# A change to a kernel

A Trainium2 kernel in raw Bass. Each change is traced through the code before it is run; then its result is given, and at the end why.

## The inputs

From the reference program:

~~~python
D_MODEL = 1024
BATCH = 1
SEQ = 256
DEPTH = 2
D_MIX = D_MODEL
D_A = D_MIX // 4
H_A = 4
HD_A = D_A // H_A
CHUNK = 128
D_B = D_MIX // 2
H_B = 4
DH_B = D_B // (2 * H_B)
D_C = D_MIX // 4
G_C = 4
GD_C = D_C // G_C
POOL_WINDOWS = (2, 4, 8, 16)
D_IN = 2 * D_A + 3 * D_B + D_C
Q_BLOCK = 128
NUM_BUCKETS = 32
MAX_EXACT = NUM_BUCKETS // 2
MAX_DISTANCE = 128
D_FF = 2816
N_EXPERTS = 8
TOP_K = 2
D_FF_EXPERT = 3584
N_DENSE = (DEPTH + 1) // 2
N_MOE = DEPTH // 2
ALPHA = (2 * DEPTH) ** 0.25
BETA = (8 * DEPTH) ** -0.25
EPS = 1e-5
F32 = jnp.float32
BRANCH_W = D_MODEL // 2
N_BRANCH = 3
NSA_HEADS = 8
NSA_GROUPS = 2
NSA_HPG = NSA_HEADS // NSA_GROUPS
NSA_DH = BRANCH_W // NSA_HEADS
NSA_KV = NSA_GROUPS * NSA_DH
CMP_BLOCK = 32
CMP_STRIDE = 16
CMP_HIDDEN = 2 * NSA_DH
SEL_BLOCK = 64
SEL_TOPK = 8
WINDOW = 512
RET_HEADS = 4
RET_DV = BRANCH_W // RET_HEADS
RET_DK = RET_DV // 2
RET_CHUNK = 128
ROPE_BASE = 10000.0
CONV_CH = BRANCH_W
CONV_WIDTH = 31
REL_BUCKETS = 32
def setup_inputs(seed=0):
    out = dict(first_inputs(seed))
    for name, value in second_inputs(seed + 1).items():
        if name != "x":
            out[name + "_2"] = value
    return out
def setup_inputs(seed=0):
    import zlib
    import numpy as np
    out = dict(_drawn_inputs(seed))
    spreads = {}
    factors = {'gmlp_bs': 6.241,
     'diff_subln_g': 4.886,
     'cmp_pe_k_2': 3.604,
     'ret_gn_2': 2.932,
     'conv_b_2': 2.988,
     'conv_ln_b_2': 6.472}
    for name, (base, spread) in spreads.items():
        noise = np.random.default_rng([zlib.crc32(name.encode()), seed]).standard_normal(out[name].shape)
        drawn = base * np.exp(spread * noise) if base else spread * noise
        out[name] = jnp.asarray(drawn.astype(out[name].dtype))
    for name, factor in factors.items():
        out[name] = (out[name] * factor).astype(out[name].dtype)
    return out
~~~

## The kernel

This version passes the check below. Parts that the changes do not touch are left out, as marked.

~~~python
import math
import numpy as np
import concourse.bass as bass
from concourse import mybir
from contextlib import ExitStack
F32 = mybir.dt.float32
F32R = mybir.dt.float32r
I32 = mybir.dt.int32
U32 = mybir.dt.uint32
ALU = mybir.AluOpType
ACT = mybir.ActivationFunctionType
AX = mybir.AxisListType
P = 128
SEQ, D = 256, 1024
TB = SEQ // P
KC = D // P
DEPTH = 2
HEADS1, DH1 = 4, 64
D_FF, N_EXP, D_FFE = 2816, 8, 3584
# ... lines 20 to 23 left out
N_CMP = SEQ // CMP_STRIDE - CMP_BLOCK // CMP_STRIDE + 1
# ... lines 25 to 37 left out
CAP, FEW = P, P // 2
# ... lines 39 to 45 left out
FF_PARTS = [[(c, min(512, D_FF - c)) for c in range(a, min(a + 1536, D_FF), 512)] for a in (0, 1536)]
FF2_PARTS = [[(c, 512) for c in range(a, a + 2048, 512)] for a in (0, 2048)]
MOE_TILES = D_FFE // 512
# ... lines 49 to 89 left out
class Ring:
    def __init__(self, count, spans):
        self.slot, self.free, self.loads, self.last = [], [], [], [-1] * len(spans)
        used = [0] * len(spans)
        for n in range(count):
            open_ = [(self.last[i], i, free) for i, of in enumerate(spans) for a, b, free in of if a <= n < b]
            last, i, free = min(open_)
# ... lines 97 to 110 left out
HIGH_PAIRS1 = sorted(range(HIGHS // 2), key=lambda i: max(HIGH1.last[2 * i:2 * i + 2]))
# ... lines 112 to 114 left out
    def take(self, k=1):
        self.n += k
        return self.n - k
class Signals:
    def __init__(self, sem, suffix=""):
# ... lines 120 to 122 left out
        self.unit_done = sem("unit_done" + suffix)
# ... lines 124 to 131 left out
        self.gated = sem("gated" + suffix)
        self.picked = sem("picked" + suffix)
class Counts:
    def __init__(self):
        self.unit, self.split, self.tile, self.full = Tally(), Tally(), Tally(), Tally()
        self.aux, self.gated, self.picked, self.own = (Tally() for _ in range(4))
        self.turned, self.silu, self.back = Tally(), Tally(), Tally()
        self.raws, self.folded, self.few_turned = Tally(), Tally(), Tally()
        self.sums, self.summed = Tally(), Tally()
PARAMS1, PARAMS2, CMP2, TABLES2, FILLS = 1 + 9 * DEPTH, 4, 4, 4, 5
RING_FULL, CMP_LOAD_AT = UNITS - 1, 12
NORM_STAGE = [1, 2, 4, None, 5, 8, 9, 12, 13]
# ... lines 144 to 151 stand in the diff
def gathered_by(r):
    return [r + 1, r + 2] if r < N_EXP and gathers(r) else [r + 1] if gathers(r) else []
def place_of(r):
    return 1 if r < N_EXP and r % 2 == 1 else 0
# ... lines 156 to 179 left out
def wait(eng, sem, value):
    if not isinstance(value, int) or value > 0:
        eng.wait_ge(sem, value)
def build(nc, A, out):
    ctx = ExitStack()
    with ctx:
        def sb(name, shape, dt=F32, where=ctx):
            return where.enter_context(nc.sbuf_tensor(name, shape, dt))
# ... lines 188 to 191 left out
        def sem(name):
            return ctx.enter_context(nc.semaphore(name))
        units_, units_low = shared("units", [P, (UNITS + 1) * 1024])
        high_ = sb("high", [P, HIGHS * 1024], F32R)
        def part(v, i, cols=1024):
            return v[:, i * cols:(i + 1) * cols]
        ring, lows, highs = ([part(v, i) for i in range(n)]
# ... lines 199 to 204 left out
        zbuf, zparts = shared("zbuf", [P, 8192])
# ... lines 206 to 226 left out
        ident, triu, before, iota = (consts[:, i * P:(i + 1) * P] for i in range(4))
# ... lines 228 to 281 left out
        gathered_many = [act_t[i][:, 0:4, :].rearrange("p c (h n) -> p (c h) n", h=2) for i in range(2)]
        gathered_few = [params_parts[:, i * 1024:(i + 1) * 1024].rearrange("p (c n) -> p c n", n=P)
                        for i in range(2)]
        def gathered(r):
            if few(r):
                both = gathered_few[place_of(r)]
# ... lines 288 to 298 left out
        hs_e = gbuf[:, 0:1024].rearrange("p (i n) -> p i n", i=2)
        sel_t = zparts[:, 2 * 4096 - 512:2 * 4096 - 256].rearrange("p (b n) -> p b n", b=TB)
        gate = small[:, 60:61]
        hide_t = [zparts[:, i * 4096:i * 4096 + D_FFE].rearrange("p (c n) -> p c n", n=CAP) for i in range(2)]
        hide_few = [hide_t[0][:, :, i * FEW:(i + 1) * FEW] for i in range(2)]
        raw_few = zbuf[:, 4096:6144].rearrange("p (i m n) -> p i m n", i=2, m=2)
# ... lines 305 to 377 left out
        tiles = [ctx.enter_context(nc.psum_tensor(f"tile{i}", [P, 512], F32)) for i in range(4)]
        aux = [ctx.enter_context(nc.psum_tensor(f"aux{i}", [P, 512], F32)) for i in range(4)]
        rows = nc.dram_tensor("bias_rows", (HEADS1 + NSA_H, REACH), F32)
        S = Signals(sem)
# ... lines 382 to 414 left out
        silu_ready = sem("silu_ready")
        ye_high_ready = sem("ye_high_ready")
        ye_ready = sem("ye_ready")
        order_ready = sem("order_ready")
        raw_ready = sem("raw_ready")
        few_silu = sem("few_silu")
        few_high = sem("few_high")
        few_low = sem("few_low")
# ... lines 423 to 442 left out
        def slot(sig_, n):
# ... lines 444 to 447 left out
            where, raw, low = (RAW1, ring1, lows1) if sig_ is S else (RAW2, ring, lows)
# ... lines 449 to 479 left out
        def _(sp):
            C = Counts()
            def unit(sig_, dst, src, n=None):
                if n is None:
                    n = C.unit.take()
                wait(sp, sig_.unit_done, done_for_load(sig_, n))
                if sig_ is S and n == LENT1:
                    sp.wait_ge(S.aux_full, MIXED1)
                memory, _, loaded, _ = slot(sig_, n)
                sp.dma_start(dst(memory), src).then_inc(loaded, 16)
            def narrow(sig_, w, c0, width, after=None):
                for r0 in range(0, D, 256):
                    unit(sig_, lambda r: r[:, 0:2 * width].rearrange("p (c n) -> p c n", c=2),
                         w[r0:r0 + 256, c0:c0 + width].rearrange("(c p) n -> p c n", p=P))
                    if after:
                        after(C.unit.n - 1)
            def wide(sig_, w, first, rows_):
                for r0 in range(first, first + rows_, P):
                    unit(sig_, lambda r: r[:, :], w[r0:r0 + P, :])
            def hidden(sig_, parts, w1s, w2):
                for part in parts:
                    for c0, width in part:
                        for w1 in w1s:
                            narrow(sig_, w1, c0, width)
# ... lines 504 to 506 left out
                    return [A[n][0, e] for n in ("moe_w1", "moe_w3", "moe_w2")]
                return [A[n][0, bass.ds(e, 1)].rearrange("o k n -> (o k) n")
                        for n in ("moe_w1", "moe_w3", "moe_w2")]
# ... lines 510 to 516 stand in the diff
                        unit(S, lambda v: v.rearrange("p (c n) -> p c n", c=EXPERT_CHUNKS),
                             w[r0:r0 + EXPERT_CHUNKS * P, t * 512:(t + 1) * 512].rearrange(
                                 "(c p) n -> p c n", p=P), None if n is None else n + m)
                    else:
                        r0 = (m - 2 * MOE_TILES * TILE_UNITS) * EXPERT_ROWS * P
                        unit(S, lambda v: v.rearrange("p (c n) -> p c n", c=EXPERT_ROWS),
                             w2[r0:r0 + EXPERT_ROWS * P, :].rearrange("(c p) n -> p c n", p=P))
# ... lines 524 to 535 left out
            def multiplied(r):
                sp.wait_ge(S.unit_done, len(STREAM1) + (r + 1) * MOE_UNITS)
                sp.wait_ge(ye_ready, 2 * r + 1)
            def load_on(dst, src, sig_=params_loaded, scattered=False):
                sp.dma_start(dst, src, allow_slow_non_contiguous=scattered).then_inc(sig_, 16)
            def store_rows():
                sp.wait_ge(rows_ready, 1)
                for i, (first, heads) in enumerate(((0, HEADS1), (HEADS1, NSA_H))):
# ... lines 544 to 595 left out
            for l in range(DEPTH):
# ... lines 597 to 601 left out
                else:
# ... lines 603 to 607 left out
                    sp.wait_ge(S.unit_done, len(STREAM1) - len(OUT1) + 1)
# ... lines 609 to 634 left out
        def _(pe):
            C = Counts()
            SG = [S]
            freed = {}
            def unit():
                n = C.unit.take()
                pe.wait_ge(SG[0].low_ready, n + 1)
                low = slot(SG[0], n)[1]
                return high_slot(SG[0], n), halves(low) if expert_unit(SG[0], n) >= 0 else low
            def products(bank, lhs, high, low, start, stop):
                nc.tensor.matmul(bank, lhs[0], high, start=start, stop=False)
                nc.tensor.matmul(bank, lhs[0], low, start=False, stop=False)
                return nc.tensor.matmul(bank, lhs[1], high, start=False, stop=stop)
# ... lines 648 to 668 left out
            def evacuated_to(n):
                for k in range(max(0, C.aux.n - 4), n):
                    evacuated(k)
# ... lines 672 to 676 left out
            def by_unit(width, lhs, when=None):
                banks, chunks = {}, 2
                for k in range(KC // chunks):
                    high, low = (v[:, 0:chunks * width].rearrange("p (c n) -> p c n", c=chunks) for v in unit())
# ... lines 681 to 690 left out
                    mm.then_inc(SG[0].unit_done, 1)
# ... lines 692 to 698 left out
            def wide(units, lhs, between={}, first=0, tail=0, entry=None, early={}):
                banks, weights, both = sum_banks(), [], (0, 1)
# ... lines 701 to 703 left out
                turned = {}
# ... lines 705 to 707 left out
                for k, b, hs_ in order:
# ... lines 709 to 719 left out
                    high, low = weights[k]
# ... lines 721 to 728 left out
                    if b == TB - 1 and 1 in hs_:
                        mm.then_inc(SG[0].unit_done, 1)
# ... lines 731 to 765 left out
            def enter(src, stage, turned=False):
# ... lines 767 to 772 left out
                for b in range(TB):
                    bank = tile_bank()
                    for k in range(KC // chunks):
                        if b == 0:
                            weights.append([v[:, :].rearrange("p (c n) -> p c n", c=chunks) for v in unit()])
                        high, low = weights[k]
# ... lines 779 to 783 left out
                        if b == TB - 1:
                            mm.then_inc(SG[0].unit_done, 1)
# ... lines 786 to 791 left out
            def hidden_layer(src, stage, parts, matrices, turn_hidden, hid_t, last_tail, early):
                enter(src, stage, True)
                entered = True
                for part in parts:
# ... lines 796 to 802 left out
                    turned = C.aux.n
# ... lines 804 to 822 left out
            for l in range(DEPTH):
                t0 = C.tile.n
# ... lines 825 to 841 left out
                wait(pe, S.tile_evac, t0 + 4)
# ... lines 843 to 859 left out
                def pool_means(g2):
                    wait(pe, S.tile_evac, t0 + 10)
# ... lines 862 to 900 left out
                def turned(u):
# ... lines 902 to 904 left out
                def values(u):
                    b, h = divmod(u, HEADS1)
                    wait(pe, S.tile_evac, t0 + 8)
# ... lines 908 to 931 left out
                if l == 0:
                    def turn_hidden(t, width):
                        pe.wait_ge(S.gated, C.gated.take() + 1)
# ... lines 935 to 938 left out
                else:
# ... lines 940 to 952 left out
                    second, bank = aux_bank(), aux_bank()
# ... lines 954 to 969 left out
                    def gather(parts, chosen, width):
                        pe.wait_ge(S.picked, C.picked.take() + 1)
                        for j in range(4):
                            bank = aux_bank()
                            for i in range(2):
                                at, steps = slice((2 * j + i) * P, (2 * j + i + 1) * P), TB * len(parts)
# ... lines 976 to 981 left out
                    def turn_gates(e):
                        bank = aux_bank()
                        for b in range(TB):
                            nc.tensor.transpose(bank[:, b * P:(b + 1) * P], sel[e][:, b, :], ident)
                        for b in range(TB):
                            mm = nc.tensor.matmul(bank[:, SEQ:SEQ + 1], sel_g[e][:, b, :], ones[:, 0:1],
                                                  start=(b == 0), stop=(b == TB - 1))
                        mm.then_inc(S.aux_full, 1)
                    def scatter():
                        for b in range(TB):
                            for h in range(2):
                                bank, at = aux_bank(), slice(h * 512, (h + 1) * 512)
                                nc.tensor.matmul(bank[:, :], sel_t[:, b, :], ye_high[:, at], start=True, stop=False)
                                nc.tensor.matmul(bank[:, :], sel_t[:, b, :], ye_low[:, at], start=False,
                                                 stop=True).then_inc(SG[0].aux_full, 1)
                    def turn_hidden_e(t):
# ... lines 998 to 1004 stand in the diff
                                at = m * 4 * FEW + c * FEW
# ... lines 1006 to 1011 stand in the diff
                            for c in range(EXPERT_CHUNKS):
                                at = slice((c % 2) * 512, (c % 2 + 1) * 512)
                                at_k = EXPERT_CHUNKS * k + c
                                nc.tensor.matmul(bank[:, :], both[:, at_k, :], high[:, c // 2, at],
                                                 start=at_k == 0, stop=False)
# ... lines 1017 to 1026 stand in the diff
                                at_k = EXPERT_CHUNKS * k + c
                                mm = products(bank[:, :], [part[:, at_k, :] for part in xg_t],
                                              high[:, c // 2, at], low[:, c // 2, at],
                                              at_k == 0, at_k == KC - 1)
                            mm.then_inc(S.unit_done, 1)
# ... lines 1032 to 1054 stand in the diff
                                pe.wait_ge(few_low, lows + MOE_TILES)
                            high, low = unit()
                            for h in range(2):
                                at = slice(h * 512, (h + 1) * 512)
                                for c in range(EXPERT_ROWS):
                                    chunk = EXPERT_ROWS * k + c
                                    both_h = hide_t[0][:, chunk, :]
                                    nc.tensor.matmul(tiles[2 + h][:, :], both_h, high[:, c, at],
                                                     start=chunk == 0, stop=False)
                                    mm = nc.tensor.matmul(tiles[2 + h][:, :], both_h, low[:, c, at],
                                                          start=False, stop=chunk == D_FFE // P - 1)
                                if k == BACK_UNITS - 1 and h == 0:
                                    mm.then_inc(S.tile_full, 1)
                            mm.then_inc(S.unit_done, 1)
                    def expert(r, _):
                        if few(r):
# ... lines 1071 to 1088 stand in the diff
                            if k == GATHER_AT and gathers(r):
# ... lines 1090 to 1095 stand in the diff
                                evacuated_to(turned + 1)
                            high, low = unit()
                            for h in range(2):
                                at = slice(h * 512, (h + 1) * 512)
                                for c in range(EXPERT_ROWS):
                                    chunk = EXPERT_ROWS * k + c
                                    mm = products(tiles[2 + h][:, :], [part[:, chunk, :] for part in hide_t],
                                                  high[:, c, at], low[:, c, at],
                                                  chunk == 0, chunk == D_FFE // P - 1)
                                if k == BACK_UNITS - 1 and h == 0:
                                    mm.then_inc(S.tile_full, 1)
                            mm.then_inc(S.unit_done, 1)
# ... lines 1108 to 1113 left out
            scatter()
            keep_busy(9)
            for l in range(DEPTH):
                t0 = C.tile.n
                def evicted(t):
                    pe.wait_ge(S2.tile_evac, t0 + 2 * (ORDER2.index(t) + 1))
# ... lines 1120 to 1155 left out
                def score_parts(dst, h, b, keys_twice, keys_low):
                    both = q_s[:, h, b * P:(b + 1) * P]
# ... lines 1158 to 1207 left out
                def turned(u):
# ... lines 1209 to 1316 left out
                def turn_hidden2(t, width):
                    pe.wait_ge(gated2, C.gated.take() + 1)
# ... lines 1319 to 1324 left out
        def _(act):
            C = Counts()
            SG = [S]
            def load(dst, src, sig_):
                act.dma_start(dst, src).then_inc(sig_, 16)
            def ahead(limit):
                while C.split.n < limit:
# ... lines 1332 to 1336 left out
                    wait(act, SG[0].unit_done, done_for_high(SG[0], n))
# ... lines 1338 to 1342 left out
            def used(units, lead=HIGHS - 1):
                C.unit.take(units)
                if expert_unit(SG[0], C.unit.n - 1) >= 0:
                    lead = EXPERT_LEAD
                ahead(min(C.unit.n + lead, END[0]))
            def evac(dst, closes, func=ACT.Copy, width=512, scale=1.0, also=None, units=None):
                n = C.tile.take()
                if closes:
                    act.wait_ge(SG[0].unit_done, C.unit.n if units is None else units)
# ... lines 1352 to 1355 left out
                nc.scalar.activation(dst, tiles[n % 4][:, 0:width], func, scale=scale).then_inc(SG[0].tile_evac, 1)
            def high_of(dst, k):
                p, n, m = dst.shape
                act.wait_ge(SG[0].aux_full, k + 1)
                C.turned.take()
                nc.scalar.activation(dst, aux[k % 4][0:p, 0:n * m].rearrange("p (n m) -> p n m", n=n),
                                     ACT.Copy).then_inc(SG[0].turned_high, 1)
# ... lines 1363 to 1419 left out
            STREAM, END = [STREAM1], [len(STREAM1)]
# ... lines 1421 to 1423 left out
            for l in range(DEPTH):
# ... lines 1425 to 1448 left out
                if l == 0:
                    highs_entered(True, 1)
                    tiles_, done = sum(map(len, FF_PARTS)), 0
                    for part in FF_PARTS:
                        back = sum(width for _, width in part) // P
                        for t, (_, width) in enumerate(part):
                            evac_tile(lambda b: hs[:, t % 2, b, 0:width], ACT.Silu, width)
                            evac_tile(lambda b: hu[:, t % 2, b, 0:width], ACT.Copy, width)
                            if t > 0:
                                done += 1
                                highs_of(hid1_t[0][:, 4 * (t - 1):4 * t, :], turned_at["hidden", done], 1)
                        used(2)
                        done += 1
                        highs_of(hid1_t[0][:, 4 * t:4 * t + width // P, :], turned_at["hidden", done], 1)
                        used(back - 2, SEAM1 if part is FF_PARTS[-1] else HIGHS - 1)
                else:
# ... lines 1465 to 1474 left out
                    act.wait_ge(S.unit_done, len(STREAM1))
                    for b in range(TB):
                        nc.scalar.activation(x_high[:, b, :], x[:, b, :], ACT.Copy).then_inc(x_high_ready, 1)
                    def highs_gathered(experts):
                        for j in range(4):
                            n = C.aux.take()
                            act.wait_ge(S.aux_full, n + 1)
                            for r in experts:
# ... lines 1483 to 1495 stand in the diff
                    def high_few(t, n):
                        act.wait_ge(S.aux_evac[n % 4], n // 4 + 1)
                        nc.scalar.activation(hide_few[0][:, 4 * t:4 * t + 4, :], prod_few[:, t % 2, :, :],
                                             ACT.Copy).then_inc(few_high, 1)
# ... lines 1500 to 1521 stand in the diff
                        back_high()
                    def back_high():
                        for h in range(2):
                            if h == 0:
                                act.wait_ge(S.tile_full, C.full.take() + 1)
                            else:
                                act.wait_ge(S.unit_done, C.unit.n)
                            nc.scalar.activation(ye_high[:, h * 512:(h + 1) * 512], tiles[2 + h][:, :], ACT.Copy,
                                                 scale=gate).then_inc(ye_high_ready, 1)
                    def expert(r, _):
# ... lines 1532 to 1551 stand in the diff
                        used(BACK_UNITS - GATHER_AT)
                        back_high()
                    C.aux.n = AUX1
                    highs_gathered([0])
# ... lines 1556 to 1559 left out
            for l in range(DEPTH):
# ... lines 1561 to 1580 left out
                for k, (dst, h) in enumerate(((hidc[:, :], hidp[:, 0, 0:2 * N_CMP]), (
# ... lines 1582 to 1597 left out
                act.wait_ge(S2.turned_high, C.turned.n)
# ... lines 1599 to 1606 left out
                for u in range(UNITS2):
# ... lines 1608 to 1615 left out
                    if u == UNITS2 - 1:
                        act.wait_ge(S2.tile_evac, C.tile.n)
                        nc.scalar.activation(z[:, 5, :, :], z[:, 5, :, :], ACT.Silu).then_inc(swish_ready, 1)
# ... lines 1619 to 1635 left out
                for b in range(TB):
                    act.wait_ge(conv_norm, 2 * l + b + 1)
                    nc.scalar.activation(o_conv[:, b, :], o_conv[:, b, :], ACT.Silu).then_inc(conv_act, 1)
# ... lines 1639 to 1646 left out
                done = l * sum(map(len, FF2_PARTS))
# ... lines 1648 to 1663 left out
        def _(pool):
# ... lines 1665 to 1668 left out
            def load_gain(norm):
# ... lines 1670 to 1673 left out
                pool.dma_start(gain[:, GAIN_ROW[norm], :], row(A[g] if l is None else A[g][l], D)).then_inc(gain_loaded[GAIN_ROW[norm]], 16)
                if b is not None:
                    pool.dma_start(gain[:, 1, :], row(A[b][l], D)).then_inc(gain_loaded[GAIN_ROW[norm]], 16)
# ... lines 1677 to 1708 left out
        def _(dve):
            C = Counts()
            SG = [S]
            STREAM = [STREAM1]
# ... lines 1713 to 1732 left out
            def low_of(dst):
                p, n, m = dst[1].shape
                bank = aux_in()
                dve.wait_ge(SG[0].turned_high, C.turned.take() + 1)
# ... lines 1737 to 1746 left out
            def summed(b, h):
                if (b, h) == (TB - 1, 1):
                    dve.wait_ge(SG[0].unit_done, C.unit.n)
# ... lines 1750 to 1759 left out
            def split(limit):
                while C.split.n < limit:
                    n = C.split.take()
                    dve.wait_ge(SG[0].high_ready, n + 1)
                    weights, low, _, _ = slot(SG[0], n)
                    high = high_slot(SG[0], n)
                    if expert_unit(SG[0], n) >= 0:
                        weights, low = halves(weights), halves(low)
                    else:
                        weights, low, high = (v[:, 0:STREAM[0][n]] for v in (weights, low, high))
                    V.tensor_tensor(low, weights, high, ALU.subtract).then_inc(SG[0].low_ready, 1)
            def used(units, lead=HIGHS - 1):
                C.unit.take(units)
                split(min(C.unit.n + lead, len(STREAM[0])))
# ... lines 1774 to 1845 left out
            def layer_norm(norm, factor, between=None, long_tail=False):
# ... lines 1847 to 1850 left out
                if between:
                    add_with_stats(1, 0, factor)
                    second = ask_block(1, add_with_stats(1, 1, factor))
# ... lines 1854 to 1858 left out
                else:
# ... lines 1860 to 1864 left out
                    second = ask_block(1, add_with_stats(1, 1, factor))
# ... lines 1866 to 1927 left out
            for l in range(DEPTH):
# ... lines 1929 to 1937 left out
                t0 = C.tile.n
# ... lines 1939 to 2038 left out
                def turned(u):
# ... lines 2040 to 2056 left out
                dve.wait_ge(S.tile_evac, t0 + 2 * (ORDER1.index(0) + 1))
# ... lines 2058 to 2096 left out
                if l == 0:
                    def hidden_in(t, width):
                        lows_of(hid1_t, 4 * t, width // P)
                    for i, part in enumerate(FF_PARTS):
                        back = sum(width for _, width in part) // P
                        for t, (_, width) in enumerate(part):
# ... lines 2103 to 2106 left out
                            V.tensor_tensor(g, g, hu[:, t % 2, :, 0:width], ALU.mult).then_inc(S.gated, 1)
# ... lines 2108 to 2210 left out
            def lows_gathered(experts):
                for j in range(4):
                    bank = aux_in()
                    dve.wait_ge(S.turned_high, C.turned.take(len(experts)) + len(experts))
                    for r in experts:
                        high, low = (part[:, 2 * j:2 * j + 2, :] for part in gathered(r))
                        ins = V.tensor_tensor(low, gathered_bank(bank, experts, r), high, ALU.subtract)
                    evac(ins)
            def gates_in():
                bank = aux_in()
                V.tensor_copy(sel_t, bank[:, 0:SEQ].rearrange("p (b n) -> p b n", b=TB))
                evac(V.tensor_copy(gate, bank[:, SEQ:SEQ + 1]))
# ... lines 2223 to 2226 left out
            def expert(r, _):
                start = C.unit.take(MOE_UNITS)
                second = start + MOE_TILES * 2 * TILE_UNITS
                end = start + MOE_UNITS + (EXPERT_LEAD if r < N_EXP else 0)
                def hidden_low(t):
                    low_of([part[:, 4 * t:4 * t + 4, :] for part in hide_t])
                def splits(done):
                    split(min(done + EXPERT_LEAD, end))
                def product_few(t):
                    bank = aux_in()
                    dve.wait_ge(few_silu, C.folded.take() + 1)
                    g = prod_few[:, t % 2, :, :]
                    evac(V.tensor_tensor(g, g, bank[:, 4 * FEW:8 * FEW].rearrange("p (c n) -> p c n", n=FEW), ALU.mult))
                def low_few(t):
                    dve.wait_ge(few_high, C.few_turned.take() + 1)
# ... lines 2242 to 2265 stand in the diff
                    back_low()
                def back_low():
                    for h in range(2):
                        dve.wait_ge(ye_high_ready, C.back.take() + 1)
                        at = slice(h * 512, (h + 1) * 512)
                        V.scalar_tensor_tensor(ye_low[:, at], tiles[2 + h][:, :], gate, ye_high[:, at],
# ... lines 2272 to 2305 stand in the diff
                split(end)
                back_low()
            assert C.aux.n == AUX1
            choose([0], rank_of, gate_of)
            assert C.unit.n == len(STREAM1)
# ... lines 2311 to 2335 left out
            for l in range(DEPTH):
                t0 = C.tile.n
                C.tile.n += 2 * len(ORDER2)
                def evicted(t):
                    dve.wait_ge(S2.tile_evac, t0 + 2 * (ORDER2.index(t) + 1))
# ... lines 2341 to 2415 left out
                high, low = (kcmp[0:64, i, :, 0:N_CMP] for i in range(2))
# ... lines 2417 to 2467 left out
                def weigh(u):
# ... lines 2469 to 2471 left out
                    pair = gates2[:, b, :].rearrange("p (h i) -> p h i", i=3)[:, h:h + 2, 1:3]
# ... lines 2473 to 2480 left out
                def rotate(b):
                    t1, t2 = turning
# ... lines 2483 to 2686 left out
~~~

## The check

Each version is built for the chip and then run in the instruction-level simulator with its race detector on. The run must end, and the outputs must be finite and agree with the reference within bounds. A version can fail by a data race, a semaphore race, a deadlock, NaN or inf, wrong values, a read of memory that it has not written, or a refusal by the build. The simulator fills memory that was never written with NaN and refuses most reads of bytes that still belong to an earlier tile.

## Change 1, to the kernel above

~~~diff
--- before.py
+++ after.py
@@ -144,8 +144,10 @@
 GAIN_ROW, GAIN_AFTER = [0, 0, 0, 0, 2, 0, 1, 2, 0], [None, 0, 1, 2, None, 4, 4, 4, 5]
 EXPERT_CHUNKS, EXPERT_ROWS = EXPERT_COLS // 512, EXPERT_COLS // D
 TILE_UNITS, BACK_UNITS = KC // EXPERT_CHUNKS, D_FFE // P // EXPERT_ROWS
-TURN_AT, GATHER_AT = 1, 4
+TURN_AFTER, TURN_AT, GATHER_AT = 1, 1, 4
 MOE_UNITS = 2 * MOE_TILES * TILE_UNITS + BACK_UNITS
+PAIRS, PAIR_UNITS = MOE_TILES // 2, 2 * TILE_UNITS
+PAIRED = 2 * PAIRS * PAIR_UNITS
 assert MOE_UNITS % EXPERT_UNITS == 0
 def gathers(r):
     return r % 2 == 0 if r < N_EXP else r < ROUNDS - 1
@@ -510,7 +512,14 @@
             def units(e, first, last, n=None):
                 w1, w3, w2 = matrices(e)
                 for m in range(first, last):
-                    if m < 2 * MOE_TILES * TILE_UNITS:
+                    if m < PAIRED:
+                        pair, k = divmod(m, 2 * PAIR_UNITS)
+                        w = w1 if k < PAIR_UNITS else w3
+                        r0 = (k % PAIR_UNITS) * 2 * P
+                        unit(S, lambda v: v.rearrange("p (c n) -> p c n", c=2),
+                             w[r0:r0 + 2 * P, pair * D:(pair + 1) * D].rearrange("(c p) n -> p c n", p=P),
+                             None if n is None else n + m)
+                    elif m < 2 * MOE_TILES * TILE_UNITS:
                         t, k = divmod(m, 2 * TILE_UNITS)
                         w = w1 if k < TILE_UNITS else w3
                         r0 = (k % TILE_UNITS) * EXPERT_CHUNKS * P
@@ -998,7 +1007,8 @@
                         pe.wait_ge(S.gated, C.gated.take() + 1)
                         turn([hs_e[:, t % 2, i * P:(i + 1) * P] for i in range(4)])
                     def fold_hidden(t):
-                        pe.wait_ge(raw_ready, 2 * C.raws.take() + 2)
+                        done = C.raws.take() - t
+                        pe.wait_ge(raw_ready, 2 * (done + min(2 * (t // 2 + 1), MOE_TILES)))
                         bank = aux_bank()
                         for m in range(2):
                             for c in range(4):
@@ -1006,6 +1016,34 @@
                                 mm = nc.tensor.matmul(bank[:, at:at + FEW], raw_few[:, t % 2, m, c * P:(c + 1) * P],
                                                       fold[:, :], start=True, stop=True)
                         mm.then_inc(S.aux_full, 1)
+                    def pair_few(banks, both, meanwhile=None):
+                        for k in range(PAIR_UNITS):
+                            high, low = unit()
+                            for t, bank in enumerate(banks):
+                                at = slice(t * 512, (t + 1) * 512)
+                                for c in range(2):
+                                    at_k = 2 * k + c
+                                    nc.tensor.matmul(bank[:, :], both[:, at_k, :], high[:, c, at],
+                                                     start=at_k == 0, stop=False)
+                                    mm = nc.tensor.matmul(bank[:, :], both[:, at_k, :], low[:, c, at],
+                                                          start=False, stop=at_k == KC - 1)
+                            mm.then_inc(S.unit_done, 1)
+                            if meanwhile:
+                                meanwhile(k)
+                    def pair_e(banks, xg_t, arrived=None, meanwhile=None):
+                        for k in range(PAIR_UNITS):
+                            if arrived is not None:
+                                evacuated_to(arrived + k + 1)
+                            high, low = unit()
+                            for t, bank in enumerate(banks):
+                                at = slice(t * 512, (t + 1) * 512)
+                                for c in range(2):
+                                    at_k = 2 * k + c
+                                    mm = products(bank[:, :], [part[:, at_k, :] for part in xg_t],
+                                                  high[:, c, at], low[:, c, at], at_k == 0, at_k == KC - 1)
+                            mm.then_inc(S.unit_done, 1)
+                            if meanwhile:
+                                meanwhile(k)
                     def tile_few(bank, both):
                         for k in range(TILE_UNITS):
                             high, low = unit()
@@ -1017,10 +1055,8 @@
                                 mm = nc.tensor.matmul(bank[:, :], both[:, at_k, :], low[:, c // 2, at],
                                                       start=False, stop=at_k == KC - 1)
                             mm.then_inc(S.unit_done, 1)
-                    def tile_e(bank, xg_t, arrived=None):
+                    def tile_e(bank, xg_t):
                         for k in range(TILE_UNITS):
-                            if arrived is not None:
-                                evacuated_to(arrived + 2 * k + 2)
                             high, low = unit()
                             for c in range(EXPERT_CHUNKS):
                                 at = slice((c % 2) * 512, (c % 2 + 1) * 512)
@@ -1032,23 +1068,31 @@
                     def few_tokens(r):
                         both = gathered_few[place_of(r)]
                         aux_done()
-                        for t in range(MOE_TILES):
-                            tile_few(tiles[2 * t % 4], both)
-                            if t == 0:
-                                pe.wait_ge(ye_ready, C.back.take(2) + 2)
-                                scatter()
-                            tile_few(tiles[2 * t % 4 + 1], both)
-                            if t == 0:
-                                turn_gates(place_of(r))
-                            if t > 0:
-                                fold_hidden(t - 1)
+                        for pair in range(PAIRS):
+                            def meanwhile(k):
+                                if k == TURN_AFTER and pair == 0:
+                                    pe.wait_ge(ye_ready, C.back.take(2) + 2)
+                                    scatter()
+                                if k == TURN_AFTER and pair > 0:
+                                    fold_hidden(2 * pair - 2)
+                                    fold_hidden(2 * pair - 1)
+                                if k == PAIR_UNITS - 1 and pair == 0:
+                                    turn_gates(place_of(r))
+                            pair_few(tiles[0:2], both, meanwhile)
+                            pair_few(tiles[2:4], both)
+                        tile_few(tiles[0], both)
+                        fold_hidden(MOE_TILES - 3)
+                        fold_hidden(MOE_TILES - 2)
+                        tile_few(tiles[1], both)
                         lows = MOE_TILES * few_before(r)
-                        pe.wait_ge(few_low, lows + MOE_TILES - 2)
+                        pe.wait_ge(few_low, lows + MOE_TILES - 3)
                         for k in range(BACK_UNITS):
                             if k == TURN_AT:
                                 fold_hidden(MOE_TILES - 1)
                             if k == GATHER_AT and gathers(r):
                                 gather(x_parts, sel_parts, gather_width(r))
+                            if k == BACK_UNITS - 6:
+                                pe.wait_ge(few_low, lows + MOE_TILES - 2)
                             if k == BACK_UNITS - 4:
                                 pe.wait_ge(few_low, lows + MOE_TILES - 1)
                             if k == BACK_UNITS - 2:
@@ -1071,18 +1115,24 @@
                             return few_tokens(r)
                         if r > 0:
                             aux_done()
-                        for t in range(MOE_TILES):
-                            tile_e(tiles[2 * t % 4], gathered_many, C.aux.n - 4 if (r, t) == (0, 0) else None)
-                            if t == 0 and r > 0:
-                                pe.wait_ge(ye_ready, C.back.take(2) + 2)
-                                scatter()
-                            tile_e(tiles[2 * t % 4 + 1], gathered_many)
-                            if t == 0:
-                                turn_gates(place_of(r))
-                            if t > 0:
-                                turn_hidden_e(t - 1)
+                        for pair in range(PAIRS):
+                            def meanwhile(k):
+                                if k == TURN_AFTER and pair == 0 and r > 0:
+                                    pe.wait_ge(ye_ready, C.back.take(2) + 2)
+                                    scatter()
+                                if k == TURN_AFTER and pair > 0:
+                                    turn_hidden_e(2 * pair - 2)
+                                    turn_hidden_e(2 * pair - 1)
+                                if k == PAIR_UNITS - 1 and pair == 0:
+                                    turn_gates(place_of(r))
+                            pair_e(tiles[0:2], gathered_many, C.aux.n - 4 if (r, pair) == (0, 0) else None, meanwhile)
+                            pair_e(tiles[2:4], gathered_many)
+                        tile_e(tiles[0], gathered_many)
+                        turn_hidden_e(MOE_TILES - 3)
+                        turn_hidden_e(MOE_TILES - 2)
+                        tile_e(tiles[1], gathered_many)
                         turned = C.aux.n
-                        evacuated_to(turned - 1)
+                        evacuated_to(turned - 2)
                         for k in range(BACK_UNITS):
                             if k == TURN_AT:
                                 turn_hidden_e(MOE_TILES - 1)
@@ -1090,6 +1140,8 @@
                                 if r == 0:
                                     pe.wait_ge(x_split, TB)
                                 gather(x_parts, sel_parts, gather_width(r))
+                            if k == BACK_UNITS - 6:
+                                evacuated_to(turned - 1)
                             if k == BACK_UNITS - 4:
                                 evacuated_to(turned)
                             if k == BACK_UNITS - 2:
@@ -1483,13 +1535,13 @@
                                 nc.scalar.activation(gathered(r)[0][:, 2 * j:2 * j + 2, :],
                                                      gathered_bank(aux[n % 4], experts, r),
                                                      ACT.Copy).then_inc(S.turned_high, 1)
-                    def raw_out(t, m):
-                        act.wait_ge(S.unit_done, C.unit.n)
-                        nc.scalar.activation(raw_few[:, t % 2, m, :], tiles[2 * t % 4 + m][:, :],
+                    def raw_out(t, m, bank):
+                        nc.scalar.activation(raw_few[:, t % 2, m, :], tiles[bank][:, :],
                                              ACT.Copy).then_inc(raw_ready, 1)
                     def silu_few(t):
                         n = C.aux.take()
                         act.wait_ge(S.aux_full, n + 1)
+                        wait(act, few_low, C.folded.take() - 1)
                         nc.scalar.activation(prod_few[:, t % 2, :, :], aux[n % 4][:, 0:4 * FEW].rearrange(
                             "p (c n) -> p c n", n=FEW), ACT.Silu).then_inc(few_silu, 1)
                         return n
@@ -1500,22 +1552,41 @@
                     def few_tokens(r):
                         folded = {}
                         C.aux.take(4)
-                        for t in range(MOE_TILES):
-                            used(TILE_UNITS)
-                            raw_out(t, 0)
-                            used(TILE_UNITS)
-                            if t == 0:
+                        for pair in range(PAIRS):
+                            t0, t1 = 2 * pair, 2 * pair + 1
+                            used(TURN_AFTER + 1)
+                            if pair > 0:
+                                for t in (t0 - 2, t0 - 1):
+                                    folded[t] = silu_few(t)
+                            used(PAIR_UNITS - TURN_AFTER - 1)
+                            if pair == 0:
                                 C.aux.take()
-                            raw_out(t, 1)
-                            if t > 1:
-                                high_few(t - 2, folded[t - 2])
-                            if t > 0:
-                                folded[t - 1] = silu_few(t - 1)
+                            act.wait_ge(S.unit_done, C.unit.n)
+                            raw_out(t0, 0, 0)
+                            raw_out(t1, 0, 1)
+                            used(1)
+                            if pair > 0:
+                                for t in (t0 - 2, t0 - 1):
+                                    high_few(t, folded[t])
+                            used(PAIR_UNITS - 1)
+                            act.wait_ge(S.unit_done, C.unit.n)
+                            raw_out(t0, 1, 2)
+                            raw_out(t1, 1, 3)
+                        used(TILE_UNITS)
+                        last = MOE_TILES - 1
+                        act.wait_ge(S.unit_done, C.unit.n)
+                        raw_out(last, 0, 0)
+                        for t in (last - 2, last - 1):
+                            folded[t] = silu_few(t)
+                        used(TILE_UNITS)
+                        for t in (last - 2, last - 1):
+                            high_few(t, folded[t])
+                        act.wait_ge(S.unit_done, C.unit.n)
+                        raw_out(last, 1, 1)
                         used(TURN_AT)
-                        high_few(t - 1, folded[t - 1])
-                        folded[t] = silu_few(t)
+                        folded[last] = silu_few(last)
                         used(GATHER_AT - TURN_AT)
-                        high_few(t, folded[t])
+                        high_few(last, folded[last])
                         if gathers(r):
                             highs_gathered(gathered_by(r))
                         used(BACK_UNITS - GATHER_AT)
@@ -1532,20 +1603,34 @@
                         END[0] = C.unit.n + MOE_UNITS + (EXPERT_LEAD if r < N_EXP else 0)
                         if few(r):
                             return few_tokens(r)
+                        def silu_out(t, bank):
+                            nc.scalar.activation(hs_e[:, t % 2, :], tiles[bank][:, :], ACT.Silu).then_inc(silu_ready, 1)
+                        def hidden_high(t):
+                            high_of(hide_t[0][:, 4 * t:4 * t + 4, :], C.aux.take())
                         if r > 0:
                             C.aux.take(4)
-                        for t in range(MOE_TILES):
-                            used(TILE_UNITS)
+                        for pair in range(PAIRS):
+                            t0, t1 = 2 * pair, 2 * pair + 1
+                            used(TURN_AFTER + 1)
+                            if pair > 0:
+                                hidden_high(t0 - 2)
+                                hidden_high(t0 - 1)
+                            used(PAIR_UNITS - TURN_AFTER - 1)
+                            if pair == 0:
+                                C.aux.take()
                             act.wait_ge(S.unit_done, C.unit.n)
-                            nc.scalar.activation(hs_e[:, t % 2, :], tiles[2 * t % 4][:, :],
-                                                 ACT.Silu).then_inc(silu_ready, 1)
-                            used(TILE_UNITS)
-                            if t == 0:
-                                C.aux.take()
-                            if t > 0:
-                                high_of(hide_t[0][:, 4 * t - 4:4 * t, :], C.aux.take())
+                            silu_out(t0, 0)
+                            silu_out(t1, 1)
+                            used(PAIR_UNITS)
+                        used(TILE_UNITS)
+                        last = MOE_TILES - 1
+                        hidden_high(last - 2)
+                        hidden_high(last - 1)
+                        act.wait_ge(S.unit_done, C.unit.n)
+                        silu_out(last, 0)
+                        used(TILE_UNITS)
                         used(TURN_AT)
-                        high_of(hide_t[0][:, 4 * t:4 * t + 4, :], C.aux.take())
+                        hidden_high(last)
                         used(GATHER_AT - TURN_AT)
                         if gathers(r):
                             highs_gathered(gathered_by(r))
@@ -2242,24 +2327,32 @@
                     high, low = (part[:, 4 * t:4 * t + 4, :] for part in hide_few)
                     V.tensor_tensor(low, prod_few[:, t % 2, :, :], high, ALU.subtract).then_inc(few_low, 1)
                 def few_tokens():
-                    splits(start + TILE_UNITS)
+                    splits(start + TURN_AFTER + 1)
                     for b in range(TB):
                         add_back(b)
-                    for t in range(MOE_TILES):
-                        splits(start + (t + 1) * 2 * TILE_UNITS)
-                        if t == 0:
-                            gates_in()
-                        if t > 1:
-                            low_few(t - 2)
-                        if t > 0:
-                            product_few(t - 1)
+                    splits(start + PAIR_UNITS)
+                    gates_in()
+                    for pair in range(1, PAIRS):
+                        before_ = start + 2 * pair * PAIR_UNITS
+                        splits(before_ + TURN_AFTER + 1)
+                        product_few(2 * pair - 2)
+                        product_few(2 * pair - 1)
+                        splits(before_ + PAIR_UNITS + 1)
+                        low_few(2 * pair - 2)
+                        low_few(2 * pair - 1)
+                    last = MOE_TILES - 1
+                    splits(start + PAIRED + TILE_UNITS)
+                    product_few(last - 2)
+                    product_few(last - 1)
                     if gathers(r):
                         choose(gathered_by(r), rank, gates)
+                    splits(second)
+                    low_few(last - 2)
+                    low_few(last - 1)
                     splits(second + TURN_AT)
-                    low_few(t - 1)
-                    product_few(t)
+                    product_few(last)
                     splits(second + GATHER_AT)
-                    low_few(t)
+                    low_few(last)
                     if gathers(r):
                         lows_gathered(gathered_by(r))
                     split(end)
@@ -2272,34 +2365,48 @@
                                                ALU.mult, ALU.subtract).then_inc(ye_ready, 1)
                 if few(r):
                     return few_tokens()
+                def gate_hidden(t, bank):
+                    dve.wait_ge(silu_ready, C.silu.take() + 1)
+                    V.tensor_tensor(hs_e[:, t % 2, :], hs_e[:, t % 2, :], tiles[bank][:, :],
+                                    ALU.mult).then_inc(S.gated, 1)
                 if r > 0:
-                    splits(start + TILE_UNITS)
+                    splits(start + TURN_AFTER + 1)
                     for b in range(TB):
                         add_back(b)
-                for t in range(MOE_TILES):
-                    splits(start + (t + 1) * 2 * TILE_UNITS)
-                    dve.wait_ge(silu_ready, C.silu.take() + 1)
-                    dve.wait_ge(S.unit_done, start + (t + 1) * 2 * TILE_UNITS)
-                    V.tensor_tensor(hs_e[:, t % 2, :], hs_e[:, t % 2, :], tiles[2 * t % 4 + 1][:, :],
-                                    ALU.mult).then_inc(S.gated, 1)
-                    if t == 0:
+                for pair in range(PAIRS):
+                    before_ = start + 2 * pair * PAIR_UNITS
+                    if pair > 0:
+                        splits(before_ + TURN_AFTER + 1)
+                        hidden_low(2 * pair - 2)
+                        hidden_low(2 * pair - 1)
+                    else:
+                        splits(before_ + PAIR_UNITS)
                         gates_in()
-                    if t > 0:
-                        hidden_low(t - 1)
-                    if (r, t) == (0, 1):
+                    splits(before_ + 2 * PAIR_UNITS)
+                    dve.wait_ge(S.unit_done, before_ + 2 * PAIR_UNITS)
+                    gate_hidden(2 * pair, 2)
+                    gate_hidden(2 * pair + 1, 3)
+                    if (r, pair) == (0, 0):
                         V.tensor_scalar(acc[:, :, :], x[:, :, :], ALPHA, None, ALU.mult)
-                    if (r, t) == (0, 3):
+                    if (r, pair) == (0, 1):
                         find_order()
-                    if (r, t) == (2, 3):
+                    if (r, pair) == (2, 1):
                         find_extra()
-                    if r == 0 and t in (2, 4):
-                        b = t // 2 - 1
+                    if r == 0 and pair > 0:
+                        b = pair - 1
                         dve.wait_ge(x_high_ready, b + 1)
                         V.tensor_tensor(x_low[:, b, :], x[:, b, :], x_high[:, b, :], ALU.subtract).then_inc(x_split, 1)
+                last = MOE_TILES - 1
+                splits(start + PAIRED + TILE_UNITS)
+                hidden_low(last - 2)
+                hidden_low(last - 1)
+                splits(second)
+                dve.wait_ge(S.unit_done, second)
+                gate_hidden(last, 1)
                 if gathers(r):
                     choose(gathered_by(r), rank, gates)
                 splits(second + TURN_AT)
-                hidden_low(MOE_TILES - 1)
+                hidden_low(last)
                 splits(second + GATHER_AT)
                 if gathers(r):
                     lows_gathered(gathered_by(r))
~~~

### Trace

1. The hunks, in order.
- Constants: `TURN_AFTER`, `PAIRS`, `PAIR_UNITS`, `PAIRED`.
- SP `units`: for `m < PAIRED`, a unit is two 128-row chunks by 1024 columns.
- PE `fold_hidden`: new `raw_ready` threshold.
- PE: new `pair_few` and `pair_e`, two banks per unit; `tile_e` loses `arrived`.
- PE `few_tokens` and `expert`: pairs over `tiles[0:2]` and `tiles[2:4]`, tile 6 in `tiles[0]`, `tiles[1]`; moved scatter, gates, folds and turns; new waits at `BACK_UNITS - 6`.
- ACT `raw_out` takes a bank and loses its `unit_done` wait; `silu_few` gains a `few_low` wait.
- ACT `few_tokens` and `expert`: reordered around pairs, touching `raw_few`, `prod_few`, `hs_e`.
- DVE `few_tokens` and the many-token path: reordered splits, products, lows, gates, `choose`.

2. Sizes. `tile_few` indexes `high[:, c // 2, at]` with 512-wide halves, and `EXPERT_ROWS` units hold 1024-wide rows. This fits a 2048-column unit: `EXPERT_CHUNKS` = 4, `EXPERT_ROWS` = 2. `MOE_TILES` = 7, so `TILE_UNITS` = 2, `BACK_UNITS` = 14, `MOE_UNITS` = 42, `PAIRS` = 3, `PAIR_UNITS` = 4, `PAIRED` = 24. Tile 6 occupies m = 24..27: `divmod(24, 4)` gives t = 6, k = 0, and the back units start at 28.

3. Does the loaded layout match the products? For m = 9, pair = 1, k = 1: rows 256..511, columns 1024..2047, stored as [p, 2, 1024]. `pair_e` at k = 1 reads `high[:, c, t*512...]` with `at_k = 2 * k + c` = 2, 3, so rows and columns agree. m = 12 gives k = 4, w3, r0 = 0, consumed by `pair_e(tiles[2:4])`. Each bank starts at `at_k` 0 and stops at 7. One group per bank, two banks open together, so no `first_mm` clears another group's bits (the Trainium skill's PSUM page puts the zero region at one bank by quadrant).

4. Are banks 0 and 1 rewritten before they are read? Pair p fills them by unit 8p+4 and pair p+1 rewrites them at index 8p+8. ACT reads them after splitting up to 8p+4+`EXPERT_LEAD`. The PE gets index 8p+8 only through `low_ready`, hence through a later ACT split, if the lead is at most 4. The definition of `EXPERT_LEAD` is in omitted lines. The same distance of four units protects banks 2 and 3 (read at 8p+8, rewritten at 8p+12, or by the back units at 28). This remains dependent on that unseen constant, so nothing is charged to it.

5. Round start. The back sums in `tiles[2]`, `tiles[3]` are read by `back_low`. Pair 0 writes those banks at unit 4, and for r > 0 the PE has waited on `pe.wait_ge(ye_ready, C.back.take(2) + 2)` after k = 1. Aux order is four scatters, then gates at k = 3; ACT takes four, then one; DVE does `add_back`, then `gates_in`. For r = 0, `evacuated_to(arrived + k + 1)` waits for group j = k, which holds chunks 2k and 2k+1. These match.

6. Many-token hidden tiles. `silu_out(t0, 0)` of pair 1 overwrites `hs_e[:, 0]`. Before it ACT ran `hidden_high(0)` and `hidden_high(1)`, which wait for the PE's transposes of both halves. At the end `hidden_high(last - 2)` and `hidden_high(last - 1)` stand before `silu_out(last, 0)`, so tile 4's transpose has finished reading slot 0. The `silu_ready` and `gated` counts are seven each. The back loop reaches tile 4's chunks 16, 17 at k = 8, `BACK_UNITS - 6`. By then the turn and the gather have taken five aux banks, and reuse of those banks already carried the evacuation waits, unless `aux_bank` (omitted) has no such wait.

7. `prod_few` reuse. `silu_few` waits `few_low` for `C.folded.take() - 1`: with first-round index 2 it needs 1, i.e. `low_few(0)`. DVE does `low_few(0)` and `low_few(1)` at pair 1, after `splits(before_ + PAIR_UNITS + 1)`. ACT gives `high_few(0)` after `used(1)`. For index 6 it needs 5, `low_few(4)`, whose `high_few(4)` is earlier on ACT. No cycle appears. The PE's back waits use 4, 5, 6, 7 lows at k = 0, 8, 10, 12, matching chunks 8t..8t+7 at two chunks per unit only if each tile is four chunks; a tile is four chunks, i.e. chunks 4t..4t+3, so tile 4 begins at chunk 16, k = 8. The thresholds hold.

8. `raw_few` between pairs. It has two tile slots, `raw_few[:, t % 2, m, :]`. Pair 1 writes tile 2 to slot 0 after `silu_few(0)` and `silu_few(1)`, each behind `act.wait_ge(S.aux_full, n + 1)`, raised by the last matmul of each fold. The folds have read both slots before `raw_out(t0, 0, 0)`. The same holds for pair 2, where tiles 2 and 3 are folded before tiles 4 and 5 are stored.

9. Does tile 6 have that protection? It uses slot 6 % 2 = 0, still holding tile 4. ACT's end is `used(TILE_UNITS)`, `act.wait_ge(S.unit_done, C.unit.n)`, `raw_out(last, 0, 0)`, and only then `for t in (last - 2, last - 1): folded[t] = silu_few(t)`. The wait is for start+26 units. On the PE the code is `tile_few(tiles[0], both)`, then `fold_hidden(MOE_TILES - 3)`, i.e. t = 4. The 26th unit's increment comes before the fold matmuls. Those read `raw_few[:, 0, 0, c * P:(c + 1) * P]`, exactly what `raw_out(6, 0, 0)` writes.

10. Could the fold's own wait order it? For t = 4, `done + min(2 * (4 // 2 + 1), 7)` is done + 6, so `raw_ready` ≥ 12 in the first few round. The six tiles of the pairs supply those 12 increments before `raw_out(6, 0, 0)` exists. The fold's wait proves only that tiles 0 to 5 were written; it neither waits for nor blocks tile 6. ACT's earlier aux waits reach only tiles 2 and 3. Its split work inside `used(2)` waits on earlier unit completions, and no fold increments `unit_done`. ACT's write and PE's read of slot 0, m = 0 are therefore unordered, and both are released by the same 26th unit.

11. The second half, `raw_out(last, 1, 1)`, comes after `silu_few(4)` and `silu_few(5)`, so m = 1 is safe. The later fold of tile 6 waits for 14 increments and is sound. Only the m = 0 write is exposed, in every few-token round.

12. Weighing. The layout, aux order, back thresholds and `hs_e` path hold on the printed lines. The bank reuse rests on an unseen lead. The write of tile 6's first raw half over tile 4's, while `fold_hidden(4)` may be reading it, has no ordering on any path shown. The race detector should meet it in the first few-token round. Finite wrong values are the lesser possibility, if the timing loses the race and the detector stays silent. The forecast is a data race on `raw_few`.

Verdict before the run: it fails with a data race (chance of passing: 5 in 100).

### Result

The version failed with a data race.

~~~text
RaceCondition: Single-core race (core 0)
WRITE(zbuf) without proper synchronization with prior op READ(zbuf) which is PE instruction #2752, but this WRITE is only synchronized with PE instructions through #2751.
Prior Instruction I-6581 :  PE Matmult wait:S[aux_evac2]>=37 out=[dt.float32@aux2_set:[[512, 128], [1, 64]]] in=[dt.float32@fold_set:[[64, 128], [1, 64]], dt.float32@zbuf_set+4096:[[8192, 128], [1, 128]]] start_tensor_calc=True stop_tensor_calc=True tile_size=(128, 128) tile_position=(0, 0) 
Current Instruction I-18215 : ACT Activation wait:S[unit_done]>=194 out=[dt.float32@zbuf_set+4096:[[8192, 128], [1, 512]]] in=[dt.float32@tile0_set:[[512, 128], [1, 512]], 0, 1, 0] func=ActivationFunctionType.Copy  update:S[raw_ready]++1
~~~

## Trying a fix

Steps 9 and 10 found this fault. The ACT line waiting `unit_done`>=194 is `raw_out(last, 0, 0)`; PE #2752, waiting `aux_evac2`>=37, is a fold matmul reading the same `zbuf`+4096, slot 0, m = 0. The repair must put tile 4's fold before that write.

~~~diff
--- before.py
+++ after.py
@@ -1575,8 +1575,8 @@
                         used(TILE_UNITS)
                         last = MOE_TILES - 1
+                        for t in (last - 2, last - 1):
+                            folded[t] = silu_few(t)
                         act.wait_ge(S.unit_done, C.unit.n)
                         raw_out(last, 0, 0)
-                        for t in (last - 2, last - 1):
-                            folded[t] = silu_few(t)
                         used(TILE_UNITS)
                         for t in (last - 2, last - 1):
~~~

Both `silu_few` calls now wait for `aux_full` from the folds of tiles 4 and 5, so tile 6 is stored after slot 0 was read. Those folds need only the twelve `raw_ready` increments per round already given, and the `few_low` waits of the two `silu_few` calls need tiles 2 and 3, so no cycle appears. No count changes. The remaining risk is a later fault that this one hid, such as bank reuse resting on the unprinted `EXPERT_LEAD`. Chance of passing: 87 in 100.

The patched version passed the check.

The pass confirms that the race is gone and that the new order brings no deadlock in the simulator; the patched version was not run on a chip. The patch cures the fault and keeps every pair. The write now also waits for tile 5's fold, though slot 0 needs only tile 4's fold. By the printed lines, moving `silu_few(last - 2)` alone before the write would also order it; that form was not run. The paragraph under the patch says that the folds need only the twelve increments. Each fold also waits for its aux bank to be evacuated, as `wait:S[aux_evac2]>=37` shows. Folds 4 and 5 follow folds 0 to 3 over four banks, and `product_few(0)` and `product_few(1)` empty the banks of folds 0 and 1 in pair 1, so this wait closes no cycle.

## Why change 1 failed

The rule, from the message and the code: a slot that another engine reads may be rewritten only when the write is ordered, directly or through other engines, after a signal that proves its last read complete, such as one raised by that read or by a later compute instruction of its engine. The passing kernel had this: `silu_few(t - 1)` preceded `raw_out(t + 1, 0)`, the slot's next write. A chip is exposed too: the Trainium skill's architecture page calls unsynchronised concurrent access to the same memory a real hazard. Whether a given chip run loses the race was not tested.

The trace in hindsight. Steps 9 and 10 decided it.

Step 6 says "By then the turn and the gather have taken five aux banks", which holds only where `gathers(r)` is true. A many-token round without a gather would take one, and its ordering line would be `evacuated_to(turned - 1)` at k = 8. Whether such a round exists depends on `few(r)`, whose definition is left out. Step 7 is false at "chunks 8t..8t+7", which it replaces itself with 4t..4t+3.

Step 4 rested on the unprinted `EXPERT_LEAD`, and step 6 on unprinted `aux_bank`. The patched version's pass settles both doubts for the simulator, since it leaves those lines unchanged.

To carry over. When a loop over double-buffered slots is regrouped, and above all where an odd last trip is written out by hand, check that the write to the reused slot is ordered after a signal that proves the slot's last read complete, such as one raised by that read or by a later compute instruction of its engine, and not merely after the matmul issued just before that read.
